# A change to a kernel

A Trainium2 kernel in Tile. Each change is traced through the code before it is run; then its result is given, and at the end why.

## The inputs

From the reference program:

~~~python
D_MODEL = 1024
BATCH = 1
SEQ = 1024
DEPTH = 1
HD = 64
QBLK = 128
A_GROUPS = 3
A_HEADS = 8
A_PATTERNS = ((128, 1), (512, 4), (2048, 16))
A_QKV_W = A_GROUPS * A_HEADS * HD
BRANCH_W = A_HEADS * HD
B_HEADS = 8
B_KV = 2
NSA_CMP_BLK = 32
NSA_CMP_STRIDE = 16
NSA_CMP_HIDDEN = 256
NSA_SEL_BLK = 64
NSA_N_SEL = 16
NSA_WINDOW = 512
C_HEADS = 8
C_KV = 2
C_WINDOW = 128
N_BRANCH = 3
DEEPNORM_ALPHA = (2 * DEPTH) ** 0.25
DEEPNORM_BETA = (8 * DEPTH) ** -0.25
LN_EPS = 1e-5
NEG = -1e30
FORCE_SCORE = 1e4
ATTN_SCALE = HD ** -0.5
IN_WIDTHS = (A_QKV_W, A_QKV_W, A_QKV_W, BRANCH_W,
             B_HEADS * HD, B_KV * HD, B_KV * HD, B_KV * HD, B_KV * HD, B_KV * HD, B_KV * HD,
             BRANCH_W, B_HEADS * 3,
             C_HEADS * HD, C_KV * HD, C_KV * HD, BRANCH_W,
             N_BRANCH * D_MODEL)
IN_COLS = sum(IN_WIDTHS)
kernel_name = "hybrid_dilated_nsa_swa_gated_deepnorm"
_drawn_inputs = setup_inputs
def setup_inputs(seed: int = 0) -> dict:
    key = jax.random.key(seed)
    ks = jax.random.split(key, 11)
    x = jax.random.normal(ks[0], (BATCH, SEQ, D_MODEL), jnp.float32)
    w_in = jax.random.normal(ks[1], (DEPTH, D_MODEL, IN_COLS), jnp.float32) * D_MODEL ** -0.5
    b_in = 0.02 * jax.random.normal(ks[2], (DEPTH, IN_COLS), jnp.float32)
    w_cmp1 = jax.random.normal(ks[3], (DEPTH, 2, NSA_CMP_BLK * HD, NSA_CMP_HIDDEN), jnp.float32) * (NSA_CMP_BLK * HD) ** -0.5
    w_cmp2 = jax.random.normal(ks[4], (DEPTH, 2, NSA_CMP_HIDDEN, HD), jnp.float32) * NSA_CMP_HIDDEN ** -0.5
    cmp_pos = 0.02 * jax.random.normal(ks[5], (DEPTH, 2, NSA_CMP_BLK, HD), jnp.float32)
    sinks = 0.5 * jax.random.normal(ks[6], (DEPTH, C_HEADS), jnp.float32)
    w_branch = jax.random.normal(ks[7], (DEPTH, N_BRANCH, BRANCH_W, D_MODEL), jnp.float32) * (BRANCH_W ** -0.5 * DEEPNORM_BETA)
    w_out = jax.random.normal(ks[8], (DEPTH, D_MODEL, D_MODEL), jnp.float32) * (D_MODEL ** -0.5 * DEEPNORM_BETA)
    ln_g = 1.0 + 0.02 * jax.random.normal(ks[9], (DEPTH, D_MODEL), jnp.float32)
    ln_b = 0.02 * jax.random.normal(ks[10], (DEPTH, D_MODEL), jnp.float32)
    return {"x": x, "w_in": w_in, "b_in": b_in, "w_cmp1": w_cmp1, "w_cmp2": w_cmp2,
            "cmp_pos": cmp_pos, "sinks": sinks, "w_branch": w_branch, "w_out": w_out,
            "ln_g": ln_g, "ln_b": ln_b}
def setup_inputs(seed=0):
    import zlib
    import numpy as np
    out = dict(_drawn_inputs(seed))
    spreads = {}
    factors = {'b_in': 8.0, 'cmp_pos': 64.0, 'sinks': 23.617, 'ln_g': 8.107, 'ln_b': 8.315}
    for name, (base, spread) in spreads.items():
        noise = np.random.default_rng([zlib.crc32(name.encode()), seed]).standard_normal(out[name].shape)
        drawn = base * np.exp(spread * noise) if base else spread * noise
        out[name] = __import__('jax').numpy.asarray(drawn.astype(out[name].dtype))
    for name, factor in factors.items():
        out[name] = (out[name] * factor).astype(out[name].dtype)
    return out
~~~

## The kernel

This version passes the check below. Parts that the changes do not touch are left out, as marked.

~~~python
from contextlib import ExitStack
import numpy as np
import concourse.bass as bass
import concourse.tile as tile
from concourse import mybir
from concourse._compat import with_exitstack
F32 = mybir.dt.float32
F32R = mybir.dt.float32r
AF = mybir.ActivationFunctionType
OP = mybir.AluOpType
PSUM = bass.MemoryType.PSUM
P = 128
S = 1024
# ... lines 14 to 21 left out
TILES = {}
# ... lines 23 to 46 left out
    at = dict(zip(names, np.concatenate([[0], np.cumsum(w)[:-1]])))
    cols = np.zeros((NT, P), np.int64)
    i = np.arange(P)
    for key, n in TILES.items():
        if isinstance(key, str):
            cols[n] = at[key] + i
        elif key[0] in ("aq", "ak", "av"):
# ... lines 54 to 61 left out
def _constants():
# ... lines 63 to 80 left out
    c = np.where((d >= 0) & (d <= 127), d, BIG).astype(f)
    ident = np.eye(P, dtype=f)
    rows = (p >= 31).astype(f)
    return np.concatenate([ident, rows, sel, far, cmp_, g1, g2, g0, c], axis=1)
C_ID, C_ROW, C_SEL = 0, 128, 129
# ... lines 86 to 92 stand in the diff
AHEAD, AHEAD_LAST, Y_FIRST = 2, 2, "b"
A_BR = dict(by_tile=1, wide=True)
# ... lines 95 to 101 stand in the diff
ORDER = {"c": ((0, 1, 2, 3), (4, 5, 6, 7)), "b": ((0, 1, 2, 3), (6, 7, 4, 5))}
@with_exitstack
def trunk(ctx: ExitStack, tc: tile.TileContext, xt, x, w, wg, bt, bv, bg, w1, w2, pos, sinks, wbr, wout,
          lng, lnb, const, out):
    nc = tc.nc
    a_slope = [float(2.0 ** (-8.0 * (i + 1) / 24)) for i in range(24)]
    b_slope = [float(2.0 ** -(i + 1)) for i in range(8)]
    cpool = ctx.enter_context(tc.tile_pool(name="cpool", bufs=1))
    dpsum = tc.tile_pool(name="psum", bufs=8, space=PSUM)
    psum = dpsum.__enter__()
    dram = ctx.enter_context(tc.tile_pool(name="dram", bufs=1, space=bass.MemoryType.DRAM))
    ident = cpool.tile([P, P], F32, name="ident")
    btile = cpool.tile([P, NT], F32, name="btile")
    sink = cpool.tile([P, 8], F32, name="sink")
    nsink = cpool.tile([P, 8], F32, name="nsink")
    gts = cpool.tile([P, 8, 24], F32, name="gts")
    rowm = cpool.tile([P, 1], F32, name="rowm")
    ydram, ystored = {}, {}
    hdram = {}
    def load(dst, src):
        nc.sync.dma_start(out=dst, in_=src)
    def store(dst, src):
        nc.sync.dma_start(out=dst, in_=src)
    free = {"act": 0.0, "dve": 0.0, "pool": 0.0, "now": 0.0}
    def busy(e, us):
        free[e] = max(free[e], free["now"]) + us
    def pick(**us):
        e = min(us, key=lambda k: max(free[k], free["now"]) + us[k])
        busy(e, us[e])
        return e
    def width(ap):
        return int(np.prod(ap.shape[1:])) / 1000.0
    def evac_copy(o, i):
        n = width(i)
        if pick(act=0.05 + 0.84 * n, dve=0.07 + 1.04 * n) == "act":
            nc.scalar.copy(o, i)
        else:
            nc.vector.tensor_copy(o, i)
    def high(o, i):
        n = width(i)
        if pick(act=0.1 + 0.84 * n, dve=0.07 + 0.53 * n) == "act":
            nc.scalar.copy(o, i)
        else:
            nc.vector.tensor_copy(o, i)
    def combine(op, o, a, b):
        n = width(a)
        e = nc.gpsimd if pick(dve=0.07 + 1.04 * n, pool=0.1 + 2.2 * n) == "pool" else nc.vector
        e.tensor_tensor(o, a, b, op=op)
    def split(o_hi, o_lo, i):
        high(o_hi, i)
        combine(OP.subtract, o_lo, i, o_hi.bitcast(F32))
    def mm3(ps, hi, lo, mh, ml, first, last):
        n = len(mh)
        for k in range(n):
            h, l = hi[:, k * P:(k + 1) * P], lo[:, k * P:(k + 1) * P]
            nc.tensor.matmul(ps, h, mh[k], start=(first and k == 0), stop=False, skip_group_check=True)
# ... lines 158 to 164 stand in the diff
    xh["t4"] = [kpool.tile([P, 512], F32R, name=f"xh_t4{j}", bufs=1) for j in range(4)]
    xl["t4"] = [kpool.tile([P, 512], F32R, name=f"xl_t4{j}", bufs=1) for j in range(4)]
    for o in XOPS:
        xh[o] = [dp.tile([P, 512], F32R, name=f"xh_{o}{j}", bufs=1) for j in range(4)]
        xl[o] = [dp.tile([P, 512], F32R, name=f"xl_{o}{j}", bufs=1) for j in range(4)]
    pairs = [(("mg", 0, 0), ("mg", 0, 1)), (("mg", 0, 2), ("mg", 0, 3)), (("cq", 0), ("cq", 1)), (("cq", 2), ("cq", 3)), ("ck", "cv")]
# ... lines 171 to 177 left out
    for b in range(3):
        pairs += [(("mg", b, d), ("mg", b, d + 1)) for d in range(0, 8, 2) if b or d > 2]
    order = pairs[::-1]
    def weights(n1, n2):
        return dp.tile([P, 2, 1024], F32, tag="raw", name=f"w{n1}", bufs=2), n1, n2
    def wsplit(v, o, n, hi, lo, e):
        both = dp.tile([P, 2, 512], F32R, tag="wop", name=f"{o}_{n}", bufs=NWOP)
        hi[o], lo[o] = both[:, 0], both[:, 1]
        nc.scalar.copy(hi[o], v)
        e.tensor_sub(lo[o], v, hi[o].bitcast(F32))
    def w_sums(v, raw, e):
        v["a11"], v["a12"], v["a22"] = raw[:, 0, :512], raw[:, 0, 512:], raw[:, 1, 512:]
# ... lines 190 to 203 left out
    def start_pair(k1, k2):
        raw, n1, n2 = weights(TILES[k1], TILES[k2])
# ... lines 206 to 211 left out
    ts = []
# ... lines 213 to 216 left out
    for j in range(4):
# ... lines 218 to 254 left out
        if j == 3:
            load(btile, bt)
            for i, (u, (k1, k2)) in enumerate(zip(early, order)):
# ... lines 258 to 261 left out
                u["ps"].append(psum.tile([P, 512], F32, tag="ps", name=f"de{TILES[k1]}_2"))
# ... lines 263 to 274 left out
        nc.scalar.activation(gts, gts, AF.Tanh, scale=0.5)
        nc.vector.tensor_scalar(gts, gts, 0.5, 0.5, op0=OP.mult, op1=OP.add)
        nc.vector.tensor_scalar(gts[:, 0, 0:24:3], gts[:, 0, 0:24:3], rowm, None, op0=OP.mult)
    def stack(key, o):
        hi = [dp.tile([P, S], F32R, tag="out", name="hi", bufs=5) for s in range(2)]
        half_ = [(slice(0, 64), slice(64, 128)), (slice(64, 128), slice(0, 64))]
        if key[0] == "aq":
            def view(t):
                return t.rearrange("p (b i r) -> p b r i", b=8, r=4)
            for t, (a, b) in zip(hi, half_):
                to = t.rearrange("p (b r i) -> p b r i", b=8, r=4)
# ... lines 286 to 288 left out
        if key[0] in ("bq", "cq"):
# ... lines 290 to 294 left out
        lo = [o.bitcast(F32R), dp.tile([P, S], F32R, tag="out", name="lo", bufs=5)]
# ... lines 296 to 303 left out
    def early_sums(u, k1, c1):
        n1 = TILES[k1]
        u["c1"] = c1
        nc.scalar.copy(u["c1"], u["ps"][0])
        u["o1"] = dp.tile([P, S], F32, tag="out", name=f"o{n1}", bufs=5)
        nc.vector.scalar_tensor_tensor(u["o1"][:, :512], u["ps"][1], btile[:, n1:n1 + 1], u["c1"],
                                       op0=OP.add, op1=OP.add)
    def dense_pair(k1, k2, queue, u):
        n1, n2 = TILES[k1], TILES[k2]
        if u:
            raw, hi, lo = u["raw"], u["hi"], u["lo"]
        else:
            raw, hi, lo = weights(n1, n2)[0], {}, {}
            load(raw[:, 0], w[n1])
            load(raw[:, 1], w[n2])
        if k1[0] == "aq":
            nc.vector.tensor_scalar(raw, raw, -0.125, None, op0=OP.mult)
            b1, b2 = btq[:, n1:n1 + 1], btq[:, n2:n2 + 1]
        else:
            b1, b2 = btile[:, n1:n1 + 1], btile[:, n2:n2 + 1]
        v = u["v"] if u else dict(zip(("s1", "s2", "s3", "s4"), two("st", f"s12_{n1}", 2) + two("st", f"s34_{n1}", 2)))
        def split(o):
            wsplit(v[o], o, n1, hi, lo, nc.vector if u is early[0] else nc.gpsimd)
        if not u:
            v["a11"] = raw[:, 0, :512]
            split("a11")
            w_sums(v, raw, nc.vector)
        put_off = not u and (k1[0] == "mg" or k1[0] in ("bg", "cg"))
# ... lines 332 to 337 stand in the diff
            mm3(ps[i], hi[a], lo[a], xh[b], xl[b], first, last)
        o1 = u["o1"] if u else dp.tile([P, S], F32, tag="out", name=f"o{n1}", bufs=5)
        o2 = dp.tile([P, S], F32, tag="out", name=f"o{n2}", bufs=5)
        def half(o, h, key, src):
            r = fold(key)
            if r > 1:
                return (o.rearrange("p (r c) -> p c r", r=r)[:, h * 512 // r:(h + 1) * 512 // r],
                        src.rearrange("p (c r) -> p c r", r=r))
            return o[:, h * 512:(h + 1) * 512], src
# ... lines 347 to 350 left out
        else:
            prod(0, "a11", "b11", True, True)
            nc.scalar.copy(c1, ps[0])
# ... lines 354 to 357 left out
        if u:
            d, e = half(o1, 1, k1, ps[0])
            nc.vector.scalar_tensor_tensor(d, e, b1, half(o1, 1, k1, tm["c2"])[1], op0=OP.add, op1=OP.add)
        prod(2, "s1", "t1", True, True)
        nc.scalar.activation(tm["c5"], ps[2], AF.Identity, bias=b2, scale=1.0)
# ... lines 363 to 377 left out
        if put_off:
            later[k2] = dram.tile([P, 512], F32, name=f"l{n2}")
# ... lines 380 to 384 left out
        for k, o in ((k1, o1), (k2, o2)):
            if k[0] in ("bq", "cq") or k in ("bsk", "bwk", "ck") or k[0] in ("aq", "ak") and k[2] == 0:
                parts = stack(k, o)
# ... lines 388 to 405 left out
    def dense_values(g):
# ... lines 407 to 410 left out
        bias = dp.tile([P, 2, 512], F32, tag="out", name=f"vb{g}", bufs=5)
# ... lines 412 to 415 left out
        def big(tag, o, bufs, dt=F32):
# ... lines 417 to 419 left out
        hi, lo = {}, {}
# ... lines 421 to 424 left out
        def prod(ps, a, b, first, last):
            for t_ in range(4):
                at = slice(t_ * P, t_ * P + P)
                to = ps[t_ // 2][:, t_ % 2 * 256:t_ % 2 * 256 + 256].rearrange("p (q d) -> p q d", q=2)
                for k in range(4):
                    c = slice(k * P, k * P + P)
                    for i, (x_, w_) in enumerate(((xh, hi), (xh, lo), (xl, hi))):
                        nc.tensor.matmul(to, x_[b][k][:, at], w_[a][:, :, c],
                                         start=(first and t_ % 2 == k == i == 0), stop=(last and k == 3 and i == 2),
                                         skip_group_check=True)
# ... lines 435 to 482 left out
        for o, i in zip(block(o21), four(bank(p2))):
            nc.scalar.copy(o, i)
        prod(p0, "a12", "b21", False, True)
        o10 = big("out", "o10", 5)
        for o, i in zip(block(o10), four(bank(p0))):
            nc.vector.tensor_tensor(o, i, b1.rearrange("p t (q d) -> p t q d", q=2), op=OP.add)
# ... lines 489 to 501 left out
        prod(p4, "a22", "t4", True, True)
        o20 = big("out", "o20", 5)
        for o, i, c in zip(block(o20), four(bank(p4)), four(flat(c3))):
            nc.vector.tensor_add(o, i, c)
        leave(1, 0, o20)
    def fold(key):
        if key in ("bck", "bcv"):
# ... lines 509 to 515 stand in the diff
            tp = psum.tile([P, 4, P], F32, tag="ps", name="tv")
            for j in range(4):
                nc.tensor.transpose(tp[:, j], vt[:, (4 * h + j) * P:(4 * h + j + 1) * P], ident)
            evac_copy(v[:, 4 * h:4 * h + 4], tp)
        hdram[k] = dram.tile([P, S], F32, name=f"h{TILES[k]}")
        store(hdram[k], v.rearrange("p a b -> p (a b)"))
    small_setup()
    gates_b()
    kc = [cpool.tile([P, 64], F32R, name=f"kc{i}") for i in range(4)]
    vc = cpool.tile([63, 2, 64], F32, name="vc")
    btq = cpool.tile([P, NT], F32, name="btq")
    nc.vector.tensor_scalar(btq, btile, -0.125, None, op0=OP.mult)
    tsplits()
    c1 = two("tm", "c1", 3)
    for u, (k1, k2) in zip(early, order):
        early_sums(u, k1, c1[0])
        c1 = c1[1:]
    for i, (k1, k2) in enumerate(order):
        if k1 == "values":
            dense_values(k2)
            continue
        dense_pair(k1, k2, nc.gpsimd if i == len(pairs) - 1 else nc.sync, early[i] if i < len(early) else None)
    dpsum.__exit__(None, None, None)
    dpool.__exit__(None, None, None)
    pools = {}
    def pool(name, **kw):
        pools[name] = tc.tile_pool(name=name, reuse_waits="tile", **kw)
        return pools[name].__enter__()
    def close(name):
        pools.pop(name).__exit__(None, None, None)
    psum = pool("apsum", bufs=2, space=PSUM)
    ap = pool("ab", bufs=2)
    def slot(name, dt=F32, shape=(P, 1024)):
        return ap.tile(list(shape), dt, tag="g", name=name, bufs=NG)
    def hslot(name, dt=F32, shape=(P, 512)):
        return ap.tile(list(shape), dt, tag="h", name=name, bufs=NH)
    def etile(n, name, i):
        return ap.tile([P, n], F32, tag=f"e{i}", name=name, bufs=NE)
# ... lines 554 to 556 left out
        return psum.tile(shape, F32, tag="s", name=name, bufs=NPS)
    def ps_t(shape, name):
        return psum.tile(shape, F32, tag="tr", name=name, bufs=NPR)
    def ps_v(name):
        return psum.tile([P, 4, P], F32, tag="pv", name=name, bufs=8 - NPS - NPR)
    waiting = {"mid": [], "back": []}
    def drain(stage, left):
        q = waiting[stage]
        while q and sum(u[0] for u in q[1:]) >= left:
            u = q.pop(0)
            u[1 if stage == "mid" else 2]()
            if stage == "mid":
                waiting["back"].append(u)
                drain("back", LAG_BACK)
    def unit(us, front, mid, back):
        free["now"] += us
        front()
        waiting["mid"].append([us, mid, back])
        drain("mid", LAG_MID)
    def flush(n=0):
        while waiting["mid"] or waiting["back"]:
            q = waiting["mid" if waiting["mid"] else "back"]
            u = q.pop(0)
            if q is waiting["mid"]:
                u[1]()
                waiting["back"].append(u)
# ... lines 583 to 585 left out
    def softmin(e, ps, strip, init, m, scale=1.0):
# ... lines 587 to 590 left out
        nc.scalar.activation(e, e, AF.Exp, bias=m, scale=-1.0, accum_out=den)
    def scale_by(e, c):
        n = width(e)
        if pick(dve=0.13 + 0.53 * n, act=0.19 + 0.84 * n) == "dve":
# ... lines 595 to 597 left out
    def gated(key, pv, gate, cols, view=lambda t: t):
# ... lines 599 to 603 left out
        if (key, h) not in ydram:
            ydram[key, h] = dram.tile([P, 512], F32, name="y_%s%d_%d" % (*key, h))
# ... lines 606 to 614 left out
    def fetch(key, t):
        load(t if len(t.shape) == 2 else t.rearrange("p a b -> p (a b)"), hdram[key])
        return t
    def branch_steps(br, out_tile, halves=(0, 1), ahead=AHEAD, wide=False, by_tile=0):
        bi = "abc".index(br)
        yh, yl, ws, wt = {}, {}, {}, {}
        def prepare_y(h, d):
            for p in range(4) if d == 0 else ():
# ... lines 623 to 625 left out
                if wide:
                    both = slot(f"y{br}{p}", F32R, shape=(P, 2, 512))
# ... lines 628 to 631 left out
        def prepare(*hds):
            for part in (prepare_y, prepare_w) if br in Y_FIRST else (prepare_w, prepare_y):
                for h, d in hds:
                    part(h, d)
        def prepare_w(h, d):
            if h == halves[0] or not by_tile:
                raw = hslot(f"wr{br}{d}")
# ... lines 639 to 641 left out
            hi, lo = ws[d]
# ... lines 643 to 649 left out
        def step(h, d):
            hi, lo, th, before = wt.pop((h, d))
            ps = psum.tile([P, 512], F32, tag="s", name="dbr", bufs=NPS)
            mm3(ps, hi, lo, [yh[h, p] for p in range(4)], [yl[h, p] for p in range(4)], True, True)
            m = hslot(f"m{br}{d}")
            busy("dve", 0.6)
            nc.vector.scalar_tensor_tensor(m, th, 1.0, ps, op0=OP.add, op1=OP.mult)
            if before is not None:
                combine(OP.add, m, m, before)
            out_tile(h, d, m)
        todo = [(h, d) for h in halves for d in range(8)]
        if by_tile:
            todo.sort(key=lambda hd: (hd[1] // by_tile, hd))
        return [(0, lambda: prepare(*todo[:ahead]))] + [
            (2.6, lambda i=i, hd=hd: (prepare(*todo[i + ahead:i + ahead + 1]), step(*hd))) for i, hd in enumerate(todo)]
# ... lines 665 to 669 left out
    def filled(n=1):
        for _ in range(n):
            if fill:
                us, step = fill.pop(0)
                step()
                free["now"] += us
                for q in waiting.values():
# ... lines 677 to 690 stand in the diff
            parts[k] = hi, lo, c
        def step(k):
            hi, lo, c = parts.pop(k)
            ps = ps_s([P, 512], "dl")
            mm3(ps, hi, lo, xh["t4"], xl["t4"], True, True)
# ... lines 696 to 698 left out
            nc.vector.scalar_tensor_tensor(c, ps, btile[:, n:n + 1], c, op0=OP.add, op1=OP.add)
            t_ = c
            if k[0] == "mg":
                nc.scalar.activation(c, c, AF.Tanh, scale=0.5)
            else:
                t_ = hslot(f"lt{n}")
                nc.scalar.activation(t_, c, AF.Tanh, scale=0.5)
                busy("dve", 0.6)
# ... lines 707 to 716 stand in the diff
            return hslot(f"{name}{which}")
        def loads():
            h = hdram["bck" if which == 0 else "bcv"]
            d["k2"] = [tmp(f"k2{s}") for s in range(2)]
            for s in range(2):
                for o in range(2):
                    load(d["k2"][s][64 * o:64 * o + 64], h[64 * s:64 * s + 64, 512 * o:512 * o + 512])
            d["pt"] = ap.tile([P, 16], F32, tag="pos", name=f"pos{which}", bufs=2)
            load(d["pt"], pos[which])
            for c in range(4):
                chunk(c)
        def chunk(c):
            w1s[c] = hslot(f"w1_{which}{c}", shape=(P, 2, 256))
            load(w1s[c], w1[which, c])
        def first(c):
            if c == 0:
                d["ph"] = ps_s([P, 256], f"ph{which}")
            if c + 4 < 8:
                chunk(c + 4)
            st = hslot("cst", shape=(P, 2, 128))
            for s in range(2):
                src = d["k2"][s][:, 2 * c:2 * c + 8 * 62 + 2]
                for j in range(2):
                    nc.vector.tensor_scalar(st[:, j, 63 * s:63 * s + 63], src[:, j:j + 8 * 62 + 1:8],
                                            d["pt"][:, 2 * c + j:2 * c + j + 1], None, op0=OP.add)
            for j in range(2):
                nc.tensor.matmul(d["ph"][:126], st[:, j, :126], w1s[c][:, j], start=(c == 0 and j == 0),
                                 stop=(c == 7 and j == 1))
        def gelu():
            x1, x2, th = [tmp(n)[:126, :256] for n in ("cx", "cx2", "cth")]
            nc.scalar.copy(x1, d["ph"][:126])
            nc.vector.tensor_mul(x2, x1, x1)
            nc.vector.tensor_scalar(x2, x2, 0.044715, 1.0, op0=OP.mult, op1=OP.add)
            nc.vector.tensor_mul(x2, x2, x1)
            nc.scalar.activation(th, x2, AF.Tanh, scale=float(np.sqrt(2.0 / np.pi)))
            nc.vector.scalar_tensor_tensor(x1, th, 1.0, x1, op0=OP.add, op1=OP.mult)
            d["x1"] = x1
            d["wt"] = tmp("cw2")[:, :128].rearrange("p (a b) -> p a b", a=2)
            load(d["wt"], w2[which])
        def turn():
            tp = ps_t([P, 2, 126], "xtp")
            for c in range(2):
                nc.tensor.transpose(tp[:, c], d["x1"][:, c * P:(c + 1) * P], ident[:126, :126])
            d["hT"] = tmp("chT")[:, :252].rearrange("p (a b) -> p a b", a=2)
            nc.vector.tensor_copy(d["hT"], tp)
        def second_k():
            hT, wt = d["hT"], d["wt"]
            po = ps_t([P, 64], "pkc")
            for s in range(2):
                for c in range(2):
                    nc.tensor.matmul(po[64 * s:64 * s + 64, :63], wt[:, c], hT[:, c, 63 * s:63 * s + 63],
                                     start=(c == 0), stop=(c == 1), skip_group_check=True)
            t = tmp("kct")[:, :64]
            nc.vector.memset(t, 0.0)
            nc.vector.tensor_scalar(t[:, :63], po[:, :63], 0.5, None, op0=OP.mult)
            for s in range(2):
                a, b = slice(64 * s, 64 * s + 64), slice(64 - 64 * s, 128 - 64 * s)
                for c in (a, b):
                    nc.vector.tensor_copy(kc[s][c], t[a])
                    nc.vector.tensor_sub(kc[2 + s][c], t[a], kc[s][a].bitcast(F32))
        def second_v():
            hT, wt = d["hT"], d["wt"]
            po = ps_t([63, 2, 64], "pvc")
            for s in range(2):
                for c in range(2):
                    nc.tensor.matmul(po[:, s], hT[:, c, 63 * s:63 * s + 63], wt[:, c],
                                     start=(c == 0 and s == 0), stop=(c == 1), skip_group_check=True)
# ... lines 784 to 792 stand in the diff
    def a_near(p, h):
        ts = [hslot(f"a0_{p}{h}{i}") for i in range(6)]
        for t, src in zip(ts, hdram["aq", p, 0] + hdram["ak", p, 0]):
            load(t, src[:, h * 512:(h + 1) * 512])
        return [t.bitcast(F32R) for t in ts]
# ... lines 798 to 804 stand in the diff
                                        con_a[:, 256 * i:256 * i + 256],
                                        a_slope[8 * g + h], None, op0=OP.mult)
            strips.append(st)
        u_, st = fetch(("ag", p), slot(f"ag{p}")), {}
        for b in range(NB):
            if b == 2:
                t[0].insert(1, a_near(p, 1))
            unit(1.6 + 0.1 * b, *a_unit(p, b, t, strips, u_, st))
            filled(A_FILL.get((p, b), 0))
    def a_unit(p, b, t, strips, gate, st):
        v0, (q1, k1, v1), (q2, k2, v2) = t[0][-1], t[1], t[2]
        v1, v2 = [v.rearrange("p (c r) d -> p r c d", r=4) for v in (v1, v2)]
        gb, bl = divmod(b, 4)
        nch = gb + 1
        wid = 32 * (b + 1)
        n0 = 256 if b else 128
        npad = nch * P
        n1 = 2 * nch
        tot = 2 * npad + n0
        u = {}
        def front():
            mn, den, rc = small(2, "mn"), small(2, "den"), small(2, "rc")
            u["e"], ps = [etile(tot, "ae", s) for s in range(2)], [ps_s([P, 2, 256], "as1") for s in range(2)]
# ... lines 828 to 838 left out
            for i in range(2):
                for j in range(max(b - 1, 0), b + 1):
# ... lines 841 to 843 left out
                    o = n0 - P if j == b else 0
                    for s in range(2):
                        nc.tensor.matmul(ps0[:, s, o:o + n], t[0][gb][s][:, bl * P:bl * P + P],
                                         t[0][j // 4][2 + 2 * i + s][:, j % 4 * P:j % 4 * P + n],
                                         start=(i == s == 0 and j == max(b - 1, 0)), stop=(i == 1),
                                         skip_group_check=True)
            for s in range(2):
                e, sp = u["e"][s], strips[s]
                e2 = e[:, :2 * npad].rearrange("p (g c) -> p g c", g=2)
                s2 = sp[:, :512].rearrange("p (g c) -> p g c", g=2)
                m = mn[:, s:s + 1]
                softmin(e2[:, :, :wid] if wid < npad else e2, ps[s][:, :, :wid] if wid < 256 else ps[s],
                        s2[:, :, 256 - wid:] if wid < 256 else s2, INIT, m)
                softmin(e[:, 2 * npad:tot], ps0[:, s, :n0], sp[:, 768 - n0:768], m, m)
                expo(e, m, den[:, s:s + 1])
            nc.vector.reciprocal(rc, den)
            for s in range(2):
                scale_by(u["e"][s], rc[:, s:s + 1])
        def mid():
            if bl == 0:
                st["pt"] = [[slot(f"apt{p}{gb}{s}{i}", shape=(P, 4, nch, P)) for i in range(2)] for s in range(2)]
            u["z"] = z = hslot("apt0", shape=(P, 2, 2, P))
            for s in range(2):
                e = u["e"][s]
                tp = ps_t([P, 4, P], "atp")
                tq = ps_t([P, 2, P], "atq") if nch == 2 else tp[:, 2:4]
                for j in range(n1):
                    nc.tensor.transpose(tp[:, j], e[:, j * P:(j + 1) * P], ident)
                for j in range(n0 // P):
                    nc.tensor.transpose(tq[:, j], e[:, (n1 + j) * P:(n1 + j + 1) * P], ident)
                for i in range(2):
                    evac_copy(st["pt"][s][i][:, bl], tp[:, i * nch:(i + 1) * nch])
                evac_copy(z[:, s, :n0 // P], tq[:, :n0 // P])
            u["pt"] = st["pt"]
        def back():
            if bl == 0:
                st["pv"] = ps_v(f"apv{p}{gb}")
            pvn = st["pv"].rearrange("p r (b i) -> p r b i", b=4)
            for j in range(n0 // P):
                kb = b + 1 - n0 // P + j
                for s in range(2):
                    nc.tensor.matmul(pvn[64 * s:64 * s + 64, :, bl], v0[:, kb, 64 * s:64 * s + 64],
                                     u["z"][:, s, j].rearrange("p (r i) -> p r i", r=4),
                                     start=(bl == 0 and j == 0), stop=False, skip_group_check=True)
            if bl < 3:
                return
            for r in range(4):
                for i, v in enumerate((v1, v2)):
                    for c in range(nch):
                        for s in range(2):
                            nc.tensor.matmul(
                                pvn[64 * s:64 * s + 64, r], v[:, r, c, 64 * s:64 * s + 64],
                                u["pt"][s][i][:, :, c, 32 * r:32 * r + 32], start=False,
                                stop=(r == 3 and i == 1 and c == nch - 1), skip_group_check=True)
            cols = slice(512 * gb, 512 * gb + 512)
            gated(("a", p), pvn.rearrange("p r b i -> p b r i"), gate[:, cols], cols,
                  lambda t: t.rearrange("p (b i r) -> p b r i", b=4, r=4))
        return front, mid, back
    def stacked(key, s, h):
        t = hslot(f"{key[0]}{key[1]}{s}{h}")
        load(t, hdram[key][s][:, h * 512:(h + 1) * 512])
# ... lines 905 to 918 stand in the diff
            for i in range(2):
                nc.tensor.matmul(pss[s], qs[s][:, bl], ks[2 * i + s][:, c0:c0 + n], start=(i == 0), stop=(i == 1))
    def halves(br, us, unit_of, first):
        for h in range(2):
            if (br, h) == ("b", 1):
                fill.extend(first_b)
            for pp in range(2):
                ps = (2 * pp, 2 * pp + 1)
                qs, gates = {}, {}
                for p in ps:
                    qs[p] = [stacked((br + "q", p), 0, h)]
                    gates[p] = hslot(f"{br}g{p}{h}")
                    qs[p].append(stacked((br + "q", p), 1, h))
                for p in ps:
                    load(gates[p], hdram[br + "g", p][:, h * 512:(h + 1) * 512])
                state = {}
                for j, b in enumerate(ORDER[br][h]):
                    for p in ps:
# ... lines 937 to 939 left out
                        if i >= first[h]:
                            filled(-(-len(fill) // (n - i)))
                        unit(us(b), *unit_of(p, b, qs[p], gates, state))
    def turned(state, b, s, c, w):
        g = c // w
        if (b, s, g) not in state:
            state[b, s, g] = (slot if w == 4 else hslot)("pt", shape=(P, w, 2, P))
        return state[b, s, g]
    def products(state, b, p, vs, w, br, gates):
        if p % 2 == 0:
            return
        if b % 2 == 0:
            state["pv"] = ps_v("pv").rearrange("p (q b) n -> p q b n", q=2)
        pv = state["pv"]
        for j, (v, n) in enumerate(vs):
            for s in range(2):
                nc.tensor.matmul(pv[64 * s:64 * s + 64, :, b % 2], v[s], state[b, s, j // w][:n, j % w],
                                 start=(j == 0), stop=(j == len(vs) - 1), skip_group_check=True)
        if b % 2 == 1:
            c = b % 4 // 2 * 256
            for i in range(2):
                q = p - 1 + i
                gated((br, q), pv[:, i].rearrange("p b n -> p (b n)"), gates[q][:, c:c + 256],
                      slice((b - 1) * P, (b + 1) * P))
    def b_unit(p, b, qs, gates, state):
# ... lines 965 to 967 left out
        tot = near + far + 64
        so, co = 896 - 128 * b, P + 56 - 8 * b
        u = {"e1": [], "e2": []}
        ntile = -(-(nsel + 64) // 512)
        cut = [0] + [(i * (nsel + 64) // ntile + 63) // 64 * 64 for i in range(1, ntile)] + [nsel + 64]
        def front():
            mn = [small(3, "mn") for s in range(2)]
            for s in range(2):
                u["e1"].append(etile(nsel, "be1", 0))
                u["e2"].append(etile(tot, "be2", 1))
            sl = [b_slope[p + 4 * s] for s in range(2)]
            for c, c1 in zip(cut, cut[1:]):
                ps = [ps_s([P, 512], "bs1") for s in range(2)]
                scores([x[:, :c1 - c] for x in ps], qs, kse, b, c, c1 - c)
                for s in range(2):
# ... lines 983 to 987 left out
                    softmin(u["e1"][s][:, i - 64:c1 - 64], ps[s][:, i - c:c1 - c], con_b[:, so + i - 64:so + c1 - 64],
# ... lines 989 to 991 left out
            for s in range(2):
                softmin(u["e2"][s][:, :near], ps[s][:, :near], con_b[:, 1024 - near:1024], INIT, mn[s][:, 2:3], sl[s])
            if far:
                ps = [ps_s([P, 512], "bs3") for s in range(2)]
                scores([x[:, :P] for x in ps], qs, kwi, b, (b - 4) * P, P)
                for s in range(2):
                    softmin(u["e2"][s][:, near:near + P], ps[s][:, :P], con_f[:, :P], mn[s][:, 2:3],
                            mn[s][:, 2:3], sl[s])
            den, rc = small(6, "den"), small(6, "rc")
            parts = [(u["e2"][s][:, near + far:], u["e1"][s], u["e2"][s][:, :near + far]) for s in range(2)]
            for s in range(2):
                for g in (1, 2, 0):
                    expo(parts[s][g], mn[s][:, g:g + 1], den[:, 3 * s + g:3 * s + g + 1])
            nc.vector.reciprocal(rc, den)
            nc.vector.tensor_mul(rc.rearrange("p (s g) -> p s g", s=2), rc.rearrange("p (s g) -> p s g", s=2),
                                 gts[:, b].rearrange("p (s h g) -> p s h g", s=2, g=3)[:, :, p])
            for s in range(2):
                for g in (1, 2, 0):
                    scale_by(parts[s][g], rc[:, 3 * s + g:3 * s + g + 1])
        def mid():
            nfar = (near + far) // P
            for s in range(2):
                e1, e2 = u["e1"][s], u["e2"][s]
                units = [(e1, j, P) for j in range(b + 1)] + [(e2, j, P) for j in range(nfar)] + [(e2, nfar, 64)]
                for u0 in range(0, len(units), 4):
                    us = units[u0:u0 + 4]
                    tp = ps_t([P, 4, P], "btp")
                    for j, (e, k, n) in enumerate(us):
                        nc.tensor.transpose(tp[:n, j], e[:, k * P:k * P + n], ident)
                    pt = turned(state, b, s, u0, 4)[:, :, p % 2]
                    nf = sum(n == P for _, _, n in us)
                    if nf:
                        evac_copy(pt[:, :nf], tp[:, :nf])
                    if nf < len(us):
                        evac_copy(pt[:64, nf], tp[:64, nf])
        def back():
            vs = [vse[:, j] for j in range(b + 1)]
            vs += [vwi[:, b + 1 - near // P + j] for j in range(near // P)]
            vs += [vwi[:, b - 4]] if far else []
            vs = [([v[:, :64], v[:, 64:]], P) for v in vs] + [([vc[:, 0], vc[:, 1]], 63)]
            products(state, b, p, vs, 4, "b", gates)
        return front, mid, back
    def c_unit(p, b, qs, gates, state):
        n = 256 if b else 128
        nk = n // P
        u = {}
        def front():
            mn, den, rc = small(2, "mn"), small(2, "den"), small(2, "rc")
# ... lines 1040 to 1051 left out
        def mid():
            tp = ps_t([P, 2, 2, P], "ctp")
            for s in range(2):
                for j in range(nk):
                    nc.tensor.transpose(tp[:, s, j], u["e"][s][:, j * P:(j + 1) * P], ident)
            for s in range(2):
                evac_copy(turned(state, b, s, 0, 2)[:, :nk, p % 2], tp[:, s, :nk])
        def back():
            vs = [vcc[:, b + 1 - nk + j] for j in range(nk)]
            products(state, b, p, [([v[:, :64], v[:, 64:]], P) for v in vs], 2, "c", gates)
        return front, mid, back
    wo, ms = {}, {}
    def split_fixed(hi, lo, t):
        nc.scalar.copy(hi, t)
        nc.vector.tensor_sub(lo, t, hi.bitcast(F32))
    def out_weights(i):
        for k in range(KT):
            w, both = hslot(f"wo{k}{i}"), slot(f"wos{k}{i}", F32R, shape=(P, 2, 512))
            load(w, wout[k][:, i * 512:(i + 1) * 512])
            wo[k, i] = both[:, 0], both[:, 1]
            split_fixed(*wo[k, i], w)
            if i == 0:
                m = hslot(f"m{k}")
                load(m, mdram[0, k])
                ms[0, k] = hslot(f"mh0{k}", F32R), hslot(f"ml0{k}", F32R)
                split_fixed(*ms[0, k], m)
    def merged(h, d, m):
        ms[h, d] = hslot(f"mh{h}{d}", F32R), hslot(f"ml{h}{d}", F32R)
        split(*ms[h, d], m)
    late = []
    def block_out(b, n=(0, 0)):
# ... lines 1083 to 1112 left out
        for ch in cols:
            nc.vector.scalar_tensor_tensor(sq[:, ch], xr[:, ch], mean, gb[:, ch], op0=OP.add, op1=OP.mult)
        nc.vector.reciprocal(f, r)
        nc.vector.scalar_tensor_tensor(f, v, f, r, op0=OP.mult, op1=OP.add)
        nc.vector.reciprocal(f, f)
        for ch in cols if b == NB - 1 else [slice(0, D)]:
            nc.vector.scalar_tensor_tensor(sq[:, ch], sq[:, ch], f, bb[:, ch], op0=OP.mult, op1=OP.add)
            late.append((out[c, ch], sq[:, ch]))
# ... lines 1121 to 1123 left out
    con_a = slot("con_a", shape=(P, 768))
    load(con_a, const[:, C_A:C_A + 768])
    t = a_load(0)
# ... lines 1127 to 1129 left out
    con_c = ap.tile([P, 256], F32, name="con_c", bufs=1)
    load(con_c, const[:, C_C:C_C + 256])
    con_f = ap.tile([P, P + CMP_W], F32, name="con_f", bufs=1)
    load(con_f, const[:, C_SEL + SEL_W:C_SEL + B_STRIP])
    for p in range(1, 4):
        if p == 3:
            *fill[:], turn, second = fill
# ... lines 1137 to 1142 stand in the diff
    load(con_b, const[:, C_SEL:C_SEL + SEL_W])
    kse, kwi = keys("bsk", kc), keys("bwk")
    vse, vwi = values("bsv"), values("bwv")
    fill += branch_steps("c", spill, **C_BR)
    first_b, last_b = branch_steps("b", spill, (0,)), branch_steps("b", merged, (1,), AHEAD_LAST, True)
# ... lines 1148 to 1152 left out
    gb, bb = slot("lng"), slot("lnb")
    load(gb, lng.to_broadcast([P, D]))
    load(bb, lnb.to_broadcast([P, D]))
    fill += last_b
    for b in range(4):
        block_out(b, T_FILL[b])
    filled(99)
    leave(1)
# ... lines 1161 to 1166 stand in the diff
    import concourse.bacc as bacc
    nc = bacc.Bacc("TRN2", target_bir_lowering=False, num_devices=1, dynamic_dma_scratch_size=4096)
    args = [nc.dram_tensor(f"in_{n}", a.shape, mybir.dt.from_np(a.dtype), kind="ExternalInput").ap()
            for n, a in arrays.items()]
    out = nc.dram_tensor("out_0", (S, D), F32, kind="ExternalOutput").ap()
# ... lines 1172 to 1207 left out
~~~

## The check

Each version is built for the chip and then run in the instruction-level simulator with its race detector on. The run must end, and the outputs must be finite and agree with the reference within bounds. A version can fail by a data race, a semaphore race, a deadlock, NaN or inf, wrong values, a read of memory that it has not written, or a refusal by the build. The simulator fills memory that was never written with NaN and refuses most reads of bytes that still belong to an earlier tile. Tile gives a tile its slot at its first write; tiles of one tag take their slots in the order in which the code first writes them, while other ready work may be reordered; a deadlock over slots is found when the kernel is built.

## Change 1, to the kernel above

~~~diff
--- before.py
+++ after.py
@@ -86,7 +86,7 @@
 C_A = C_SEL + SEL_W + P + CMP_W
 C_C = C_A + 768
 B_STRIP = SEL_W + P + CMP_W
-NG, NH, NE, NPS = 22, 36, 4, 4
+NG, NH, NE, NPS = 20, 36, 4, 4
 LAG_MID, LAG_BACK = 3.5, 2.0
 NWOP = 9
 C1, C2 = 2, 4
@@ -95,7 +95,7 @@
 C_BR = dict(by_tile=1)
 NPR = 3
 C_FIRST, B_FIRST = (2, 0), (5, 3)
-A_FILL = {(0, 0): 2, (0, 1): 1, (0, 2): 2, (0, 3): 3, (0, 4): 3, (0, 5): 1, (0, 6): 1, (0, 7): 2, (3, 5): 1, (3, 7): 1}
+A_FILL = {(0, 0): 3, (0, 1): 1, (0, 2): 2, (0, 3): 3, (0, 4): 3, (0, 5): 1, (0, 6): 1, (0, 7): 2, (3, 5): 1, (3, 7): 1}
 A_FILL.update({(1 + i // 8, i % 8): 1 for i in range(14)})
 NFIRST = 3
 T_FILL = ((0, 1), (1, 1), (1, 1), (1, 2))
@@ -158,7 +158,8 @@
             nc.tensor.matmul(ps, h, ml[k], start=False, stop=False, skip_group_check=True)
             nc.tensor.matmul(ps, l, mh[k], start=False, stop=(last and k == n - 1), skip_group_check=True)
     XOPS = ("b11", "b22", "t3", "b21", "t2", "t1")
-    kpool = ctx.enter_context(tc.tile_pool(name="kpool", bufs=1))
+    kept = tc.tile_pool(name="kept", bufs=1, side="right")
+    kpool = kept.__enter__()
     dpool = tc.tile_pool(name="dpool", bufs=2)
     dp = dpool.__enter__()
     xh, xl = {}, {}
@@ -332,6 +333,10 @@
         for o in ("s2", "s1", "s3", "a22") if u else ("s2", "s1", "a12", "s3", "s4", "a22"):
             if o != "a22" or not put_off:
                 split(o)
+            elif (k1, k2) in order[-2:]:
+                ready[k2] = [kstrip(f"l{x}{n2}", 512, F32R) for x in "hl"]
+                nc.scalar.copy(ready[k2][0], v["a22"])
+                nc.gpsimd.tensor_sub(ready[k2][1], v["a22"], ready[k2][0].bitcast(F32))
         ps = [u and i == 0 or psum.tile([P, 512], F32, tag="ps", name=f"dn{n1}_{i}") for i in range(5)]
         tm = dict(zip(("c1", "c5", "c2", "c3"), two("tm", f"c15{n1}", 3) + two("tm", f"c23{n1}", 3)))
         def prod(i, a, b, first, last):
@@ -509,7 +514,9 @@
             return 2
         return 4 if key[0] in ("aq", "ak") and key[2] > 0 else 1
     turning = []
-    later = {}
+    later, ready = {}, {}
+    def kstrip(name, n, dt=F32):
+        return kpool.tile([P, n], dt, tag="ks", name=name, bufs=4)
     def to_tokens(k, vt):
         v = dp.tile([P, 8, P], F32, tag="out", name="vt", bufs=5)
         for h in range(2):
@@ -677,14 +684,17 @@
                     if q:
                         q[-1][0] += us
     def late_steps():
-        keys_ = sorted(later, key=lambda k: (k[0] != "mg" or k[1] > 0, k[0] == "mg", k[1:]))
+        keys_ = sorted(later, key=lambda k: (k not in ready, k[0] != "mg" or k[1] > 0, k[0] == "mg", k[1:]))
         parts = {}
         def prepare(k):
             n = TILES[k]
-            raw, c = hslot(f"lr{n}"), hslot(f"lc{n}")
-            hi, lo = hslot(f"lh{n}", F32R), hslot(f"ll{n}", F32R)
+            c = hslot(f"lc{n}")
+            load(c, later[k])
+            if k in ready:
+                parts[k] = *ready[k], c
+                return
+            raw, hi, lo = hslot(f"lr{n}"), hslot(f"lh{n}", F32R), hslot(f"ll{n}", F32R)
             load(raw, w[n][:, 512:])
-            load(c, later[k])
             nc.scalar.copy(hi, raw)
             busy("act", 0.6)
             nc.gpsimd.tensor_sub(lo, raw, hi.bitcast(F32))
@@ -707,10 +717,15 @@
                 nc.vector.scalar_tensor_tensor(t_, t_, 1.0, c, op0=OP.add, op1=OP.mult)
             store(hdram[k][:, :512], t_)
         def both(i):
-            if i + 1 < len(keys_):
+            if i + 1 < len(keys_) and i + 1 > len(ready):
                 prepare(keys_[i + 1])
             step(keys_[i])
-        return [(0, lambda: prepare(keys_[0]))] + [(2.7, lambda i=i: both(i)) for i in range(len(keys_))]
+        def begin():
+            for k in keys_[:len(ready)]:
+                prepare(k)
+        steps = [(2.7, lambda i=i: both(i)) for i in range(len(keys_))]
+        n = len(ready)
+        return [(0, begin)] + steps[:n] + [(0, lambda: prepare(keys_[n]))] + steps[n:]
     def compress_steps(which):
         w1s, d = {}, {}
         def tmp(name):
@@ -784,9 +799,10 @@
             nc.vector.tensor_scalar(vc, po, 0.5, None, op0=OP.mult)
         return [(0, loads)] + [(1.0, lambda c=c: first(c)) for c in range(8)] + [
             (0, gelu), (0.3, turn), (0.3, second_v if which else second_k)]
-    def a_load(p):
+    def a_load(p, also=lambda: None):
         t = {g: [fetch((x, p, g), slot(f"{x}{p}{g}")) for x in ("aq", "ak")] for g in (1, 2)}
         t[0] = [a_near(p, 0)]
+        also()
         for g in range(3):
             t[g].append(fetch_values(p, g))
         return t
@@ -798,7 +814,7 @@
     def a_attention(p, t):
         strips = []
         for s in range(2):
-            st = slot(f"ast{p}{s}", shape=(P, 768))
+            st = kstrip(f"ast{p}{s}", 768) if p else slot(f"ast{p}{s}", shape=(P, 768))
             h = 2 * p + s
             for i, g in enumerate((1, 2, 0)):
                 nc.vector.tensor_scalar(st[:, 256 * i:256 * i + 256],
@@ -905,14 +921,14 @@
         return t.bitcast(F32R)
     def keys(key, first=None):
         n = 64 if first else 0
-        ts = [slot(f"{key}{i}", shape=(P, 1024 + n)) for i in range(4)]
+        ts = [xp.tile([P, 1024 + n], F32, name=f"{key}{i}", bufs=1) if first else slot(f"{key}{i}") for i in range(4)]
         for i, t in enumerate(ts):
             load(t[:, n:n + 1024], hdram[key][i])
             if first:
                 nc.vector.tensor_copy(t[:, :n].bitcast(F32R), first[i])
         return [t.bitcast(F32R) for t in ts]
     def values(key):
-        return fetch(key, slot(key, shape=(P, 8, P)))
+        return fetch(key, slot(key, shape=(P, 8, P)) if key == "cv" else xp.tile([P, 8, P], F32, name=key, bufs=1))
     def scores(pss, qs, ks, b, c0, n):
         bl = slice(b % 4 * P, b % 4 * P + P)
         for s in range(2):
@@ -1137,6 +1153,8 @@
             first_a = branch_steps("a", spill, **A_BR)
             fill += first_a[:C1] + [turn] + first_a[C1:C2] + [second] + first_a[C2:]
         a_attention(p, a_load(p))
+    kept.__exit__(None, None, None)
+    xp = pool("extra", bufs=1, side="right")
     kc_, vcc = keys("ck"), values("cv")
     halves("c", lambda b: 0.9, c_unit, C_FIRST)
     con_b = slot("con_b")
@@ -1161,6 +1179,7 @@
     for b in range(4, 8):
         block_out(b)
         leave(0 if b == 7 else 1)
+    close("extra")
     close("ab")
     close("apsum")
 def build(arrays):
~~~

### Trace

1. The diff, in order.
- `NG` goes from 22 to 20, so tag "g" of pool "ab" has two slots fewer.
- `A_FILL[(0, 0)]` goes from 2 to 3, one more popped step.
- `kpool` becomes the right-side pool "kept", closed by hand.
- `dense_pair` writes `ready[k2]`, two [P, 512] F32R tiles of tag "ks", for the last two pairs.
- `kstrip` adds tag "ks", 4 buffers.
- `late_steps` takes ready keys first, with a `begin` step and a separate `prepare(keys_[n])`.
- `a_load` gets an `also` hook.
- The strips of `p` = 1 to 3 move from "g" to "ks".
- The "bsk" keys and the "bsv" and "bwv" values move to a new right-side pool "extra".
- "kept" closes after branch A, "extra" opens there, and "extra" closes before "ab".

2. `ready` contents. The old path loads `w[n][:, 512:]` with n = `TILES[k2]`. The new one copies `v["a22"]`, which `w_sums` sets to `raw[:, 1, 512:]`, and `load(raw[:, 1], w[n2])` fills it. The -0.125 scaling is only for "aq". `order[-2:]` holds the pairs ending in ("mg",0,3) and ("mg",0,1), both put off if not early. The copy runs on ScalarE from SBUF and the subtract on GpSimd from SBUF, so no PSUM operand reaches GpSimd. The bytes and names match.

3. Trips of `late_steps`, with `len(ready)` = 2. The list is `begin`, step 0, step 1, `prepare(keys_[2])`, step 2 and so on. `both(0)` tests 1 > 2 and `both(1)` tests 2 > 2, so neither prepares. `both(2)` tests 3 > 2 and prepares key 3. The last trip fails `i + 1 < len(keys_)`. Each key is prepared once, before its step. The list is one item longer, and the extra pop at (0, 0) takes it up: `p` = 0 now pops 3+1+2+3+3+1+1+2 = 16, formerly 15. Alignment from `p` = 1 on is kept.

4. Tag "ks". Four ready tiles come first, then two strips each for `p` = 1, 2, 3. Strips of `p` = 1 take the slots of a ready pair, whose readers are late steps. `p` = 3 takes the slots of `p` = 1, whose strips are read only in `front()`, which `unit` runs at once. No strip reader is deferred to `mid` or `back`, so this tag drains.

5. Does "extra" overwrite live bytes of "kept"? Its tiles are four of 1088 × 4 = 4352 B and two of 4096 B, 25600 B, against 16384 + 4 × 3072 = 28672 B in "kept". The last reads of `xh["t4"]` are late steps, of the strips the A fronts; `reuse_waits="tile"` is passed by `pool`, so the new writes wait for those tiles. `xp` is assigned before `keys("bsk", kc)`, while "ck" and "cv" take the `slot` path. Nothing stale is read.

6. Space. In phase "ab", "g" goes from 22 × 4352 = 95744 to 20 × 4096 = 81920 B, while "kept" adds 12288 B: 1536 B less in all. In the dense phase the 12288 B are pure growth: operands 98304, raw 16384, wop 36864, out 20480 and "t4" 16384, plus "ks" 12288, give 200704 B. The sizes made by `two` and `NT` are not printed. If "tm" and "st" are 4096 B per buffer they add 20480 B, and about 3616 B of `cpool` gives 224800 B against 224 KiB less the 4096 B scratch, 225280 B. That is tight, and the total cannot be fully formed; no printed line exceeds it.

7. "g" in branch A. At a turn from one `p` to the next the live tiles are `con_a` 1, old values 3, old gate 1, old apt 4, new loads 7, new gate 1 and new apt 4: 21. That is one over 20. Formerly two strips made it 23 over 22. The old `back` needs no new "g" tile, so it can run ahead and free eight slots. For `p` = 0 the fixed need is 1 + 7 + 2 + 1 + 8 = 19. No cycle arises here.

8. "g" in branches C and B. Held tiles were bsk 4, bwk 4, bsv, bwv and `con_b`, 11 of 22. They are now bwk 4 and `con_b`, 5 of 20. That leaves 15 for the `turned` tiles against 11 before, so B has more room.

9. "g" at the end, where nothing was moved out. `out_weights(i)` makes `both = slot(f"wos{k}{i}", F32R, shape=(P, 2, 512))` for each of `KT` values of k. With 1024 model rows that is 8 per column half, 16 for both. Every block writes all 1024 columns and needs every `wo[k, i]`, so all 16 live until block 7. `gb, bb = slot("lng"), slot("lnb")` are likewise read by every block. That is 18 slots held to the end.

10. After those loads comes `fill += last_b`, built as `branch_steps("b", merged, (1,), AHEAD_LAST, True)`, so `wide` is true. Its `prepare_y` runs `both = slot(f"y{br}{p}", F32R, shape=(P, 2, 512))` for p = 0..3. `step` passes `[yh[h, p] for p in range(4)]` to `mm3`, so all four must live together, through d = 7. The need is 18 + 4 = 22: exactly the old `NG`, two above the new one.

11. Can the 18 be released first? Blocks 4 to 7 read the second token half `ms[1, d]`, which `merged` writes from these steps. The trips: y0 takes slot 19, y1 takes slot 20, y2 waits. A slot frees only when some weight or `lng`/`lnb` has its last reader, block 7. Block 7 waits for `ms[1, d]`, which waits for `mm3`, which waits for y2. Reordering ready work cannot help, because no instruction inside the cycle is ready.

12. What is left out: the calls of `out_weights` and the body of `block_out`. Block 0 finishes all columns in the printed `late.append((out[c, ch], sq[:, ch]))`, so both weight halves are needed in block 0. `T_FILL[0]` = (0, 1) allows only one `last_b` pop there. Only weights first written after the y tiles would escape the cycle, and the order of the printed lines makes that unlikely.

13. Weighing. The data paths, step lists and the reuse of "kept" close. The dense-phase space is a lesser risk. The leading fault is the slot cycle on tag "g": 16 output weights, two norm rows and four y tiles against 20 slots, on any schedule. The build is expected to report a deadlock.

Verdict before the run: it deadlocks (chance of passing: 17 in 100).

### Result

The version deadlocked.

~~~text
DeadlockException: Deadlock detected!
Tile yb2_15354 (needed by I-15355, InstTensorCopy from kernel.py::145) is waiting for a slot of tag 'g' of pool 'ab' (bufs=20); all of that tag's slots are held by lnb_15277, lng_15276, wos00_15081, wos01_15237, wos10_15092, wos11_15242, wos20_15103, wos21_15247, wos30_15114, wos31_15252, wos40_15125, wos41_15257, wos50_15136, wos51_15262, wos60_15147, wos61_15267, wos70_15158, wos71_15272, yb0_15344, yb1_15349.
If the tiles on a line above must be live at the same time, raise bufs= for their tag or give some of them another tag.
  line 1224, in kernel: nc = build(arrays)
  line 1191, in build: with tile.TileContext(nc, schedule_with_timeline_sim=True) as tc:
~~~

## Trying a fix

Steps 9 to 11 found this cycle. The 20 holders named are sixteen `wos` tiles, `lng_15276`, `lnb_15277`, `yb0_15344` and `yb1_15349`; `yb2_15354` waits and `yb3` would follow. The norm rows can use dead B key slots in "extra", keeping `NG` at 20.

~~~diff
--- before.py
+++ after.py
@@ -922,5 +922,6 @@
     def keys(key, first=None):
         n = 64 if first else 0
-        ts = [xp.tile([P, 1024 + n], F32, name=f"{key}{i}", bufs=1) if first else slot(f"{key}{i}") for i in range(4)]
+        ts = [xp.tile([P, 1024 + n], F32, tag=f"xk{i}", name=f"{key}{i}", bufs=1) if first else slot(f"{key}{i}")
+              for i in range(4)]
         for i, t in enumerate(ts):
             load(t[:, n:n + 1024], hdram[key][i])
@@ -1169,5 +1170,5 @@
     flush()
     out_weights(1)
-    gb, bb = slot("lng"), slot("lnb")
+    gb, bb = [xp.tile([P, 1024], F32, tag=f"xk{i}", name=n, bufs=1) for i, n in enumerate(("lng", "lnb"))]
     load(gb, lng.to_broadcast([P, D]))
     load(bb, lnb.to_broadcast([P, D]))
~~~

Tag "g" now needs 16 weights plus four y tiles, exactly 20, the same zero slack as 18 plus four in 22. Each 4096 B norm row fits a 4352 B key slot, so "extra" stays 25600 B; its write waits for the key's last B front, which needs no norm row. Remaining risks are the tight dense-phase space, a fault in the pool handover from "kept", or a left-out "g" user near the end. The repair looks likelier to pass than not. Chance of passing: 80 in 100.

The patched version passed the check.

The pass confirms that the slot cycle is gone and that the dense-phase space and the handover from "kept" to "extra" hold under the check; the patched version was not run on a chip. The patch cures the fault and keeps `NG` at 20. The two row loads now wait for the last reads of two "bsk" keys. Calling those slots dead rested partly on left-out lines. No other printed line needs the same mending.

## Why change 1 failed

The rule that decides the case is that a tag whose `bufs` slots are all held by tiles that must be live together with the tile that waits needs more slots, or some of those tiles need another tag. It comes from how slots are handed out, and the message states both cures. Before the change these lines were protected only because `NG` = 22 fitted the output phase exactly. The tiles that the change moved out of "g" are needed in earlier phases, so they gave this phase nothing back.

On a chip. The build stops while the instructions are being ordered, so no program exists and nothing reaches a chip.

The trace in hindsight. The forecast was right. Steps 9 to 11 decided it, with y2 named as the waiter.

Step 8 is headed branches C and B but counts only B's tiles; `keys("ck")` and `values("cv")` also take five "g" slots during C. Steps 7 and 8 also leave out the eight "g" tiles `ya` that `branch_steps("a", spill, **A_BR)` makes with `wide=True`, four for each half; when that step is popped rests on left-out lines.

Step 11's reader of `ms[1, d]` and step 12's reading of the call order rested on left-out lines. The ids settle the order: wos71_15272 and lnb_15277 precede yb0_15344.

Step 6's space sum guessed unprinted sizes. The patched version keeps the "ks" lines and the size of "extra" and passed, so the space suffices, though the sum itself stays unchecked.

To carry over. When a change lowers the buffer count of a shared tag, recount the simultaneously live tiles in every phase that still uses the tag, especially one from which nothing was moved.
